# A change to a kernel

A Trainium2 kernel in raw Bass. Each change is traced through the code before it is run; then its result is given, and at the end why.

## The inputs

From the reference program:

~~~python
D_MODEL = 1024
BATCH = 1
SEQ = 256
DEPTH = 2
N_MIXERS = 2
HEAD_DIM = 64
N_HEADS = D_MODEL // HEAD_DIM
N_RWKV = (DEPTH + 1) // 2
N_MOBA = DEPTH // 2
DECAY_LORA = max(32, int(round(1.8 * D_MODEL ** 0.5 / 32)) * 32)
AAA_LORA = max(32, int(round(1.8 * D_MODEL ** 0.5 / 32)) * 32)
GATE_LORA = max(32, int(round(0.6 * D_MODEL ** 0.8 / 32)) * 32)
GN_EPS = HEAD_DIM * 1e-5
MOBA_BLOCK = 256
MOBA_TOPK = 3
Q_CHUNK = 128
ROPE_THETA = 10000.0
D_FF = -(-8 * D_MODEL // (3 * 256)) * 256
ALPHA = (2 * DEPTH) ** 0.25
BETA = (8 * DEPTH) ** -0.25
LN_EPS = 1e-5
DEPTH_2 = 1
N_MEM = 256
D_MIX = D_MODEL
ML_HEADS = 4
ML_DH = D_MIX // 2 // ML_HEADS
ML_W = ML_HEADS * ML_DH
ML_CHUNK = 64
CONV_W = 4
FX_HEADS = 8
FX_DH = (D_MIX - ML_W) // FX_HEADS
FX_W = FX_HEADS * FX_DH
Q_BLOCK = 128
X_HEADS = 4
X_DH = D_MODEL // X_HEADS
D_FF_2 = 4 * D_MODEL
EPS = 1e-6
IN_SIZES = (2 * ML_W, ML_W, ML_W, ML_HEADS, ML_HEADS, FX_W, FX_W, FX_W, FX_HEADS)
def setup_inputs(seed=0):
    out = dict(first_inputs(seed))
    for name, value in second_inputs(seed + 1).items():
        if name != "x":
            out[name + "_2"] = value
    return out
def setup_inputs(seed=0):
    import zlib
    import numpy as np
    out = dict(_drawn_inputs(seed))
    spreads = {}
    factors = {'rwkv_w1': 7.351,
     'rwkv_w2': 7.217,
     'rwkv_a0': 5.047,
     'rwkv_k_k': 7.266,
     'rwkv_k_a': 4.284,
     'rwkv_gn_g': 4.895,
     'rwkv_gn_b': 7.794,
     'ml_conv_b_2': 8.0,
     'ml_b_i_2': 64.0,
     'ml_b_f_2': 31.176,
     'fx_b_f_2': 26.648,
     'ln_x_2': 5.053,
     'ln_mem_2': 3.577}
    for name, (base, spread) in spreads.items():
        noise = np.random.default_rng([zlib.crc32(name.encode()), seed]).standard_normal(out[name].shape)
        drawn = base * np.exp(spread * noise) if base else spread * noise
        out[name] = __import__('jax').numpy.asarray(drawn.astype(out[name].dtype))
    for name, factor in factors.items():
        out[name] = (out[name] * factor).astype(out[name].dtype)
    return out
~~~

## The kernel

This version passes the check below. Parts that the changes do not touch are left out, as marked.

~~~python
from contextlib import ExitStack
import numpy as np
import concourse.bass as bass
from concourse import mybir
F32 = mybir.dt.float32
F32R = mybir.dt.float32r
ALU = mybir.AluOpType
ACT = mybir.ActivationFunctionType
AX_X = mybir.AxisListType.X
P = 128
T = 256
TT = T // P
C = 1024
KT = C // P
HD = 64
NEG = -1.0e30
SLAB = 2048
RAW = 3
WS = 3
# ... lines 20 to 25 left out
GLORA = 160
# ... lines 27 to 120 left out
    at, out = 0, {}
# ... lines 122 to 126 left out
def over(ap, n):
    return ap.unsqueeze(1).broadcast_to([ap.shape[0], n, ap.shape[1]])
def along(ap, n):
    return ap.unsqueeze(2).broadcast_to([ap.shape[0], ap.shape[1], n])
def build(nc, d, out, upto=99):
    plan, first = weight_plan()
    n_slabs = len(plan)
    with ExitStack() as ctx:
        def sb(name, shape, dt=F32, where=None):
            return (where or ctx).enter_context(nc.sbuf_tensor(name, shape, dt))
        def sem(name):
            return ctx.enter_context(nc.semaphore(name))
        ps = ctx.enter_context(nc.psum_tensor("ps", [P, 8, 512], F32))
        w_raw = sb("w_raw", [P, RAW, SLAB])
        w_hi = sb("w_hi", [P, WS, SLAB], F32R)
        w_lo = sb("w_lo", [P, WS, SLAB], F32R)
        x_tm = sb("x_tm", [P, TT, C])
        mix_hi = sb("mix_hi", [P, KT, T], F32R)
        mix_lo = sb("mix_lo", [P, KT, T], F32R)
# ... lines 146 to 160 left out
        with ExitStack() as a_rw:
            ar = sb("ar", [P, KT, TT, 2, P], where=a_rw)
# ... lines 163 to 168 left out
            sw, av, kk = (sb(n, [P, 16, P], where=a_rw) for n in ("sw", "av", "kk"))
            sig_g = sb("sig_g", [P, T], where=a_rw)
            sig_g2 = sb("sig_g2", [GLORA - P, T], where=a_rw)
            with ExitStack() as a:
# ... lines 173 to 176 left out
                mixed = sb("mixed", [P, 2, KT, T], where=a)
# ... lines 178 to 180 left out
            g1 = x_tm[:, :, :].rearrange("p t c -> p (t c)")[:, 0:KT * GLORA].rearrange("p (k n) -> p k n", k=KT)
            with ExitStack() as a:
# ... lines 183 to 193 left out
                y_last = sb("y_last", [P, TT * 4, HD], where=a)
                u_m = sb("u_m", [P, 256], where=a)
                sa_m = sb("sa_m", [P, TT, 256], where=a)
                state = sb("state", [P, 2, HD], where=a)
# ... lines 198 to 200 left out
                ymean, yvar, minus_half, yrs, last_mean, last_var, last_sd, last_rs = (sb(n, [P, TT * 4], where=a) for n in (
                    "ymean", "yvar", "minus_half", "yrs", "last_mean", "last_var", "last_sd", "last_rs"))
# ... lines 203 to 208 stand in the diff
            akrk_m = (x_tm[:, :, :].rearrange("p t (h s c) -> p t h s c", h=4, s=2), akrk_b)
        def rc(name, lo=0, n=None):
            at, m = cols_r[name]
            return rw_c[:, at + lo:at + (n or m)]
# ... lines 213 to 262 left out
        raw_loaded = [sem(f"raw_loaded{i}") for i in range(RAW)]
        hi_done, lo_done, slab_done = sem("hi_done"), sem("lo_done"), sem("slab_done")
        dve_step, act_step, pool_step = sem("dve_step"), sem("act_step"), sem("pool_step")
        consts_loaded, par_loaded, x_loaded, xt_loaded = (
            sem("consts_loaded"), sem("par_loaded"), sem("x_loaded"), [sem("xt_loaded0"), sem("xt_loaded1")])
        lora1_loaded, lora2_loaded = sem("lora1_loaded"), sem("lora2_loaded")
        out_stored = sem("out_stored")
        eps_set = sem("eps_set")
        def wait_slab(eng, i, r=0, per=0):
            eng.wait_ge(lo_done, i + 1 + r * per)
# ... lines 273 to 275 left out
        pe_step = sem("pe_step")
        HEADS = [0, 2, 1, 3]
        mixed_ready = sem("mixed_ready")
        mix_hi_done, mix_lo_done = sem("mix_hi_done"), sem("mix_lo_done")
        lora1_mm, lora1_out = sem("lora1_mm"), sem("lora1_out")
        proj_taken = sem("proj_taken")
        chain_ready, chain_taken = sem("chain_ready"), sem("chain_taken")
        side_ready, side_act, side_dve = sem("side_ready"), sem("side_act"), sem("side_dve")
        kk2_ready, rkr_ready, cum_ready, exp_done, prep_ready, nt_ready = (
# ... lines 285 to 290 stand in the diff
        gate_lora_loaded, kmod_ready, kk_ready, a_ready, ymean_ready, ysq_ready = (
            sem(n) for n in ("gate_lora_loaded", "kmod_ready", "kk_ready", "a_ready", "ymean_ready",
                             "ysq_ready"))
        (C_U0, C_SA0, C_V0, C_SB0, C_ST, C_Y0, C_U1, C_SA1, C_V1, C_SB1, C_Y1) = range(11)
        CHAIN = (C_U0, C_SA0, C_V0, C_SB0, C_ST, C_U1, C_SA1, C_V1, C_SB1, C_Y0, C_Y1)
        LAST_CHAIN = (C_U0, C_SA0, C_V0, C_SB0, C_ST, C_Y0, C_U1, C_SA1, C_V1, C_SB1, C_Y1)
        chain_at = lambda g, k: len(CHAIN) * g + (CHAIN if g < 3 else LAST_CHAIN).index(k)
        (S_W, S_A, S_KK, S_BON, S_BK, S_AB, S_NT, S_BA0, S_KA0, S_BA1, S_KA1, S_G, S_YT, S_YU) = range(14)
# ... lines 299 to 304 stand in the diff
        def chain_steps(g, slot):
            return [(g - 1, k) for k in CHAIN_SLOTS[slot]] if g and slot < len(CHAIN_SLOTS) else []
        def side_steps(g, slot):
            steps = [(g - 2 if k == S_YT else g - 1 if k in OF_LAST else g, k) for k in SIDE_SLOTS[slot]]
            return [(n, k) for n, k in steps if 0 <= n < 4]
# ... lines 310 to 317 stand in the diff
        side_bank = lambda n: 6 + n % 2
        def wait_side(eng, n):
# ... lines 320 to 327 stand in the diff
                             "xlo_ready", "xtm_ready"))
        gain_loaded = sem("gain_loaded")
        ffn_act, ffn_taken, hid_hi_done, hid_ready = (
            sem(n) for n in ("ffn_act", "ffn_taken", "hid_hi_done", "hid_ready"))
        p_taken = sem("p_taken")
        late_loaded = sem("late_loaded")
        rot_ready, rope_done, scores_ready, masked_ready, exp_ready, p_ready, pt_ready, pt_taken = (
            sem(n) for n in ("rot_ready", "rope_done", "scores_ready", "masked_ready", "exp_ready", "p_ready",
                             "pt_ready", "pt_taken"))
        o_ready, o_taken, o_lo_done = sem("o_ready"), sem("o_taken"), sem("o_lo_done")
        conv_ready, silu_ready, gate_mm, gate_abs, gate_ln, gate_rows, gate_tr, gate_cols, em_ready = (
            sem(n) for n in ("conv_ready", "silu_ready", "gate_mm", "gate_abs", "gate_ln", "gate_rows", "gate_tr",
                             "gate_cols", "em_ready"))
        row_ready, row_taken, w_ready, ml_var, ml_sd, ml_ready, ml_tr, ml_fm = (
            sem(n) for n in ("row_ready", "row_taken", "w_ready", "ml_var", "ml_sd", "ml_ready", "ml_tr", "ml_fm"))
        bank_done = sem("bank_done")
        rstd_ready, xn0_ready, xn_act, xn_dve = sem("rstd_ready"), sem("xn0_ready"), sem("xn_act"), sem("xn_dve")
        mem_loaded, final_ready = sem("mem_loaded"), sem("final_ready")
# ... lines 346 to 382 left out
        def _(sp):
            def load_g(g):
                at = slice(256 * g, 256 * g + 256)
                for dst, src in ((g2, d["g2"][0:P]), (g2b, d["g2"][P:GLORA])):
                    sp.dma_start(dst[:, :], src[:, at]).then_inc(gate_lora_loaded, 16)
                if g:
                    sp.wait_ge(y_ready, g)
                for dst, src in ((gn_g, d["gn_g"]), (gn_b, d["gn_b"])):
                    sp.dma_start(dst[:, :], src[:, at].partition_broadcast(P)).then_inc(gn_loaded, 16)
            sp.dma_start(par[:, :], d["params"]).then_inc(par_loaded, 16)
            for n, k in enumerate((slice(0, KT // 2), slice(KT // 2, KT))):
                sp.dma_start(xt[:, k, :], d["xT"][:, k]).then_inc(xt_loaded[n], 16)
            def load(i, r=0, per=0):
                if i >= RAW:
                    wait_slab(sp, i - RAW, r, per)
                src = d["weights"][i + r * per] if per else d["weights"][i]
# ... lines 399 to 405 stand in the diff
                    load_g(0)
                if i == 16:
                    for g in range(1, 4):
                        sp.wait_ge(side_ready, side_at(g - 1, S_G) + 1)
                        if g == 3:
                            sp.wait_ge(chain_ready, chain_at(2, C_Y1) + 1)
                            sp.dma_start(x_tm[:, :, :], d["x"]).then_inc(x_loaded, 16)
# ... lines 413 to 420 left out
        def _(act):
            link = chain(act, act_step)
            def hi(i, r=0, per=0):
                if i >= n_slabs:
                    return
                act.wait_ge(raw_loaded[i % RAW], 16 * (i // RAW + 1) + r * (16 * per // RAW))
                if i >= WS:
                    act.wait_ge(slab_done, i - WS + 1 + r * per)
                nc.scalar.copy(w_hi[:, i % WS, :], w_raw[:, i % RAW, :]).then_inc(hi_done, 1)
            def take_proj(i):
                act.wait_ge(slab_done, i + 1)
                n, g = i // 4, i % 4
                if n == 2:
                    nc.scalar.copy(v_tm[:, :, 256 * g:256 * g + 256],
                                   ps[:, v_bank(i), :].rearrange("p (a b) -> p a b", a=2)).then_inc(proj_taken, 1)
                else:
                    dst = (r_fm, k_fm)[n]
                    nc.scalar.copy(dst[:, 4 * g:4 * g + 4, :],
                                   ps[:, i % 4, :].rearrange("p (a b) -> p a b", a=4)).then_inc(proj_taken, 1)
                hi(i + WS)
            def mix_high(q, dst, k=slice(0, KT)):
                act.wait_ge(mixed_ready, q + 1 + (k.stop == KT))
                nc.scalar.copy(dst[:, k, :], mixed[:, q % 2, k, :]).then_inc(mix_hi_done, 1)
# ... lines 444 to 448 left out
            nc.scalar.dma_start(g1[:, :, :], d["g1"]).then_inc(lora1_loaded, 16)
# ... lines 450 to 458 left out
            act.wait_ge(lora1_mm, 1)
            nc.scalar.activation(lora_wa[0:LORA, :], ps[0:LORA, 4, 0:T], ACT.Tanh)
            nc.scalar.copy(lora_wa[LORA:2 * LORA, :], ps[LORA:2 * LORA, 4, 0:T]).then_inc(lora1_out, 1)
# ... lines 462 to 468 left out
            def side(g, k):
                n = side_at(g, k)
                act.wait_ge(side_ready, n + 1)
# ... lines 472 to 477 stand in the diff
                    ins = nc.scalar.activation(k_squared[:, at, :], k_fm[:, at, :], ACT.Square,
                                               scale=pcol("rwkv_k_k", 2 * g + m))
                ins.then_inc(kk2_ready, 1)
            def exponentials(g):
                act.wait_ge(cum_ready, g + 1)
                if g:
                    act.wait_ge(prep_ready, g)
                    act.wait_ge(a_ready, g)
# ... lines 486 to 489 left out
            def side_step(g, k):
                z = side(g, k)
                if k in (S_W, S_A):
                    name, dst = (("rwkv_w0", sw), ("rwkv_a0", av))[k == S_A]
                    for m in range(2):
                        ins = nc.scalar.activation(dst[:, 4 * g + 2 * m:4 * g + 2 * m + 2, :], z[:, T * m:T * m + T].rearrange(
                            "p (t c) -> p t c", t=2), ACT.Sigmoid, bias=pcol(name, 2 * g + m))
                elif k == S_KK:
                    ins = nc.scalar.activation(norm_k[:, 4 * g:4 * g + 4, :], z.rearrange("p (a b) -> p a b", a=4), ACT.Sqrt)
                elif k == S_BON:
                    ins = nc.scalar.copy(bon[:, g, :], z[:, 0:8])
# ... lines 501 to 513 stand in the diff
                z = chain_bank(g, k)
# ... lines 515 to 531 left out
            def take_near(g):
                n = side_at(g, S_NT)
                act.wait_ge(side_ready, n + 1)
                nc.scalar.copy(nt_m[:, :, :, :].rearrange("p t h c -> p (t h c)"), ps[:, side_bank(n), :]).then_inc(nt_ready, 1)
            def last_deviation(t):
                act.wait_ge(yvar_ready, 4 + t)
# ... lines 538 to 566 stand in the diff
                    for n, k in side_steps(g, slot):
                        if k not in BY_DVE:
# ... lines 569 to 574 stand in the diff
                if k == C_ST:
                    hi(first["rwkv_o"] + WS)
                elif k == C_U1:
                    last_deviation(0)
                elif k == C_SA1:
# ... lines 580 to 588 stand in the diff
            def norm_tokens(q, src):
                name, g_at, b_at, e, mean = NORMS[q]
                for t in range(TT):
                    if q == 5:
                        act.wait_ge(mem_loaded, 16)
                    else:
                        act.wait_ge(stat_ready, 2 * (q - (q > 5)) + t + 1)
                    if mean:
                        nc.scalar.activation(sd[:, t:t + 1], mv[:, t, 1:2], ACT.Sqrt, bias=eps_c[:, e:e + 1]).then_inc(sd_ready, 1)
                    else:
                        link(nc.scalar.activation(xn[:, t, :], src[:, t, :], ACT.Square, accum_out=square[:, t:t + 1]))
                        nc.scalar.activation(sd[:, t:t + 1], square[:, t:t + 1], ACT.Sqrt, scale=1.0 / C,
                                             bias=eps_c[:, e:e + 1]).then_inc(sd_ready, 1)
                    if q in (3, 8) or (t == 0 and not mean):
                        continue
                    act.wait_ge(rstd_ready, 2 * q + t + 1)
                    at = slice(0, 512) if t else slice(0, C)
                    if mean:
                        ins = nc.scalar.activation(xn[:, t, at], src[:, t, at], ACT.Identity, scale=rstd[:, t:t + 1],
                                                   bias=shift[:, t:t + 1])
                    else:
                        ins = nc.scalar.activation(xn[:, t, at], src[:, t, at], ACT.Copy, scale=rstd[:, t:t + 1])
                    ins.then_inc(xn_act if t else xn0_ready, 1)
# ... lines 612 to 623 left out
            def high_part(q, i):
                if i in (1, 2):
                    act.wait_ge(xfm_ready, 2 * FM_NORMS.index(q) + i)
# ... lines 627 to 632 stand in the diff
                feature_major(q, 3)
                high_part(q, 3)
# ... lines 635 to 643 left out
            def ffn(name):
                s0, n, h0, per, rounds = FFN[name]
                slabs = per * (2 if name == "ff2" else 3)
                def step(j, r=0):
                    up, down = ffn_slabs(name, j)
                    if j < n:
# ... lines 650 to 659 left out
                        nc.scalar.copy(hid_hi[:, j % 2, :], hid[:, j % 2, :]).then_inc(hid_hi_done, 1)
# ... lines 661 to 683 left out
            def take_pt(u, dst, n):
                act.wait_ge(pt_ready, u + 1)
                nc.scalar.copy(dst[:, u % 4, 0:n], ps[:, 4 + u % 4, 0:n]).then_inc(pt_taken, 1)
            def take_o(o, bank, o_sb, f2, ready=None):
# ... lines 688 to 690 left out
                z = ps[:, bank, :].rearrange("p (a b) -> p a b", a=2)
# ... lines 692 to 699 stand in the diff
            nc.scalar.dma_start(gate_w[:, :, :], d["gate_w"]).then_inc(late_loaded, 16)
# ... lines 701 to 879 left out
        def _(dve):
# ... lines 881 to 885 left out
            def lo(i, r=0, per=0):
                if i >= n_slabs:
                    return
                dve.wait_ge(hi_done, i + 1 + r * per)
                V.tensor_tensor(w_lo[:, i % WS, :], w_raw[:, i % RAW, :], w_hi[:, i % WS, :].bitcast(F32),
                                ALU.subtract).then_inc(lo_done, 1)
            def mix(q, ks=slice(0, KT)):
# ... lines 893 to 900 left out
                ins.then_inc(mixed_ready, 1)
            def mix_low(n, q, dst, high, k=slice(0, KT)):
                dve.wait_ge(mix_hi_done, n + 1 + (k.stop == KT))
                V.tensor_tensor(dst[:, k, :], mixed[:, q % 2, k, :], high[:, k, :].bitcast(F32),
                                ALU.subtract).then_inc(mix_lo_done, 1)
# ... lines 906 to 926 left out
            lo(7)
            dve.wait_ge(slab_done, 4)
# ... lines 929 to 935 stand in the diff
                ins = V.tensor_scalar(rk_sel[:, k, :], rc("headsel"), pcol("rwkv_r_k", k), None, ALU.mult)
            link(ins)
            flat = lambda t: t.rearrange("p a b -> p (a b)")
            def decays(g):
                k4 = slice(4 * g, 4 * g + 4)
                wait_side(dve, side_at(g, S_W))
                if g:
                    dve.wait_ge(exp_done, g)
                else:
                    dve.wait_ge(lora1_mm, 2)
# ... lines 946 to 951 left out
                V.tensor_tensor(cum[:, :, :], cum[:, :, :], along(smid[:, :], P), ALU.subtract).then_inc(cum_ready, 1)
            def modified_k(g):
                k4 = slice(4 * g, 4 * g + 4)
                wait_side(dve, side_at(g, S_A))
                if g:
                    dve.wait_ge(prep_ready, g)
# ... lines 958 to 962 left out
                V.scalar_tensor_tensor(kmod[:, :, :], kmod[:, :, :], 1.0, k_fm[:, k4, :], ALU.add, ALU.mult).then_inc(kmod_ready, 1)
            def normalized_k(g, m):
                at = slice(4 * g + 2 * m, 4 * g + 2 * m + 2)
                wait_side(dve, side_at(g, S_KK))
                link(V.tensor_scalar(norm_k[:, at, :], norm_k[:, at, :], 1e-12, None, ALU.max))
                link(V.reciprocal(norm_k[:, at, :], norm_k[:, at, :]))
                V.tensor_tensor(kk[:, at, :], kk[:, at, :], norm_k[:, at, :], ALU.mult).then_inc(kk_ready, 1)
            def a_tilde(g):
# ... lines 971 to 975 left out
                V.scalar_tensor_tensor(k_fm[:, k4, 1:P], kk[:, k4, 1:P], -1.0, e_pos[:, :, 0:P - 1],
                                       ALU.mult, ALU.mult).then_inc(a_ready, 1)
# ... lines 978 to 981 left out
            def y_variance(g):
                dve.wait_ge(ysq_ready, g + 1)
                V.tensor_reduce(yvar[:, :], y_sq[:, :, :], AX_X, ALU.add).then_inc(yvar_ready, 1)
# ... lines 985 to 993 stand in the diff
                link(V.tensor_reduce(mean, y, AX_X, ALU.add))
# ... lines 995 to 1000 stand in the diff
                dve.wait_ge(bonus_ready, 1)
                flat2 = y.rearrange("p h c -> p (h c)")
                link(V.tensor_tensor(flat2, flat2, e_neg[:, 2 * t:2 * t + 2, :].rearrange("p a c -> p (a c)"), ALU.mult))
                V.tensor_tensor(flat2, flat2, e_pos[:, 2 * t:2 * t + 2, :].rearrange("p a c -> p (a c)"), ALU.add)\
                 .then_inc(y_ready, 1)
            def take_scores(g):
                dd = dd_m[g % 2]
                n = side_at(g, S_AB)
                dve.wait_ge(side_ready, n + 1)
                V.tensor_tensor(dd[:, :, 0, :, :], ps[:, side_bank(n), :].rearrange("p (t h c) -> p t h c", t=TT, h=4),
                                rc("level0").unsqueeze(1).unsqueeze(1).broadcast_to([P, TT, 4, HB]), ALU.mult).then_inc(side_dve, 1)
                dve.wait_ge(nt_ready, g + 1)
                V.tensor_tensor(dd[:, :, 1, :, :], ps[:, side_bank(n + 1), :].rearrange("p (t h c) -> p t h c", t=TT, h=4),
                                rc("level0T").unsqueeze(1).unsqueeze(1).broadcast_to([P, TT, 4, HB]), ALU.mult).then_inc(side_dve, 1)
# ... lines 1015 to 1021 stand in the diff
                    dve.wait_ge(side_ready, n + q + 1)
# ... lines 1023 to 1027 left out
                    else:
                        flat2 = z.rearrange("p h s c -> p h (s c)")
                        ins = V.tensor_tensor(akrk_m[g % 2][:, t, at, :, :].rearrange("p h s c -> p h (s c)"), flat2,
                                              over(rc("strict", 0, 2 * P), 2), ALU.mult)
                    ins.then_inc(side_dve, 1)
# ... lines 1033 to 1039 stand in the diff
                    else:
# ... lines 1041 to 1066 stand in the diff
                    if slot == 4 and g > 1:
                        mix_out_low(g - 2)
# ... lines 1069 to 1075 left out
                    if g:
                        if slot == 6:
                            y_mean(g - 1)
# ... lines 1079 to 1089 stand in the diff
            def add_product(src, scale, t, n, last_slab, product, base=0):
                if t and n:
# ... lines 1092 to 1096 left out
            def norm_tokens(q, src, scale=None, last_slab=None, product=None):
                name, g_at, b_at, e, mean = NORMS[q]
                def add(t, n):
# ... lines 1100 to 1160 left out
            def norm(q, *how):
                norm_tokens(q, *how)
                feature_major(q, 1)
                low_part(q, 0)
                feature_major(q, 2)
                for i in range(1, 4):
                    low_part(q, i)
# ... lines 1168 to 1175 left out
            def ffn(name):
                s0, n, h0, per, rounds = FFN[name]
                slabs = per * (2 if name == "ff2" else 3)
                def step(j, r=0):
                    up, down = ffn_slabs(name, j)
                    if j < n:
# ... lines 1182 to 1194 left out
                        V.tensor_tensor(hid_lo[:, j % 2, :], hid[:, j % 2, :], hid_hi[:, j % 2, :].bitcast(F32),
                                        ALU.subtract).then_inc(hid_ready, 1)
# ... lines 1197 to 1222 left out
            def out_low(o, o_sb, f2):
                dve.wait_ge(o_taken, o + 1)
                V.tensor_tensor(mix_lo[:, f2, :], o_sb[:, :, :], mix_hi[:, f2, :].bitcast(F32),
# ... lines 1226 to 1234 stand in the diff
            norm(1, x_tm, ALPHA, first["ffn0"] + 32, 2)
            after(first["ffn0"] + 32)
            dve.wait_ge(late_loaded, 80)
            cos, sin = rope_c[:, 0:T], rope_c[:, T:2 * T]
            def rope(g, n):
# ... lines 1240 to 1245 left out
                V.tensor_tensor(dst[:, :, :], dst[:, :, :], rt[:, :, :], ALU.add).then_inc(rope_done, 1)
# ... lines 1247 to 1423 left out
        def _(pe):
# ... lines 1425 to 1464 left out
            mm = nc.tensor.matmul
            fence = chain(pe, pe_step)
# ... lines 1467 to 1483 left out
            def head(h):
                return slice(HD * (h % 2), HD * (h % 2) + HD), h // 2
            def halves_of(h):
                return slice(HB * h, HB * h + HB)
            def side_step(g, k):
# ... lines 1489 to 1510 left out
                elif k in PAIRS:
                    t, src = int(k in (S_BA1, S_KA1)), b_t if k in (S_BA0, S_BA1) else k_t
                    both = (z, free_side(n + 1))
# ... lines 1514 to 1520 left out
                else:
                    pe.wait_ge(y_ready, g + 1 + (k == S_YU))
# ... lines 1523 to 1527 left out
            def decay_and_rate(g):
                n = side_at(g, S_W)
                both = (free_side(n), free_side(n + 1))
                for m in range(2):
                    for q, z in enumerate(both):
                        f = slice(LORA * q, LORA * q + LORA)
                        last = mm(z[:, T * m:T * m + T], wa2[f, 256 * g + P * m:256 * g + P * m + P], lora_wa[f, :],
                                  start=True, stop=True)
# ... lines 1536 to 1541 stand in the diff
                for phase in range(2):
                    for t in range(TT):
                        for m in range(2):
                            for hf in range(2):
                                for z, q in ((ab, phase), (nt, 1 - phase)):
                                    f, s = slice(HD * q, HD * q + HD), 2 * q + m
                                    at = slice(256 * t + HB * s, 256 * t + HB * s + HB)
                                    b_h, a_h = b_t[f, 2 * m + t, halves_of(hf)], ar[f, 2 * g + m, t, 0, halves_of(hf)]
                                    if z is ab:
                                        ab_last = mm(z[halves_of(hf), at], b_h, a_h, start=True, stop=True)
                                    else:
                                        nt_last = mm(z[halves_of(hf), at], a_h, b_h, start=True, stop=True)
                    if phase == 0:
# ... lines 1555 to 1583 stand in the diff
                elif k in (C_V0, C_V1):
                    pe.wait_ge(chain_taken, chain_at(g, k))
                    for s, h in enumerate(HEADS):
                        last = mm(z[HB:P, HD * h:HD * h + HD], off_g[:, t, s, :], sa_m[0:HB, t, HD * h:HD * h + HD],
                                  start=False, stop=s == 3)
                elif k == C_ST:
                    pe.wait_ge(chain_taken, chain_at(g, k))
                    for h in range(4):
                        q, m = head(h)
                        o = z[q, HD * m:HD * m + HD]
                        mm(o, bk_tm[:, 0, m, q], sa_m[:, 0, HD * h:HD * h + HD], start=True, stop=False)
# ... lines 1595 to 1613 stand in the diff
                pe.wait_ge(proj_taken, i - 3)
                wide_fm(i, mix_hi, mix_lo, i % 4)
                if i == 4:
# ... lines 1617 to 1649 stand in the diff
                                for f in (halves_of(0), halves_of(1)):
                                    last = mm(ps[f, 2 + 2 * t, at], nt_m[f, t, h], dd[f, t, 0, h], start=True, stop=True)
# ... lines 1652 to 1658 left out
                        last.then_inc(inv_ready[t], 1)
                        for step in links[t:t + 1]:
# ... lines 1661 to 1666 stand in the diff
                f, c = tok(t), slice(512 * n, 512 * n + 512)
# ... lines 1668 to 1674 left out
            units = [(i, t, n) for i in range(3) for t in range(TT) for n in range(2)]
# ... lines 1676 to 1682 stand in the diff
                chain_step(3, k)
            side_step(3, S_G)
            out_unit(*units[7])
            chain_step(3, C_V1)
            side_step(2, S_YT)
            chain_step(3, C_SB1)
# ... lines 1689 to 1698 stand in the diff
            def transposes(q):
# ... lines 1700 to 1955 left out
    for which, names in CONST_SETS.items():
# ... lines 1957 to 1969 left out
~~~

## The check

Each version is built for the chip and then run in the instruction-level simulator with its race detector on. The run must end, and the outputs must be finite and agree with the reference within bounds. A version can fail by a data race, a semaphore race, a deadlock, NaN or inf, wrong values, a read of memory that it has not written, or a refusal by the build. The simulator fills memory that was never written with NaN and refuses most reads of bytes that still belong to an earlier tile. The race detector takes semaphore waits and drains, with what follows from them, as order. Queue order serves between TensorE's matmuls and transposes, except in the row-tile case below; on another engine it does not order a compute instruction's write after an earlier compute instruction's read, whatever the distance. It also counts as data races, when nothing orders them, two engines on one PSUM bank and 32-partition quadrant, reads included; two matmuls from different row tiles of one tiling mode into one bank and quadrant; and two Pool instructions in which different Q7 cores both read or both write the same 16 partitions, the cores being counted from each operand's start partition. A wait on an engine's compute instruction covers its earlier compute instructions. Most reads of SBUF or PSUM bytes last written under another tensor's name are refused, padding included.

## Change 1, to the kernel above

~~~diff
--- before.py
+++ after.py
@@ -203,6 +203,7 @@
             g_sb, y_sq, y_fm, y_sb = (w_raw[:, RAW - 1, 512 * n:512 * n + 512].rearrange("p (a b) -> p a b", a=m)
                                 for n, m in ((0, TT), (1, TT * 4), (2, 2), (3, TT * 4)))
             y_last_sq = cum[:, :, :].rearrange("p a (b c) -> p (a b) c", c=HD)
+            y_last_fm = kk[:, 0:4, :].rearrange("p (a b) c -> p a (b c)", a=2)
             g_last = kmod[:, :, :].rearrange("p (t a) c -> p t (a c)", t=TT)
             k_squared = rb[:, :, :, :, :].rearrange("p n t h c -> p (n t h) c")
             norm_k = akrk_b[:, :, :, :, :].rearrange("p t h s c -> p (t h s) c")
@@ -285,6 +286,7 @@
             sem(n) for n in ("kk2_ready", "rkr_ready", "cum_ready", "exp_done", "prep_ready", "nt_ready"))
         inv_ready = [sem(f"inv_ready{t}") for t in range(TT)]
         inv_taken = [sem(f"inv_taken{t}") for t in range(TT)]
+        near_taken = [sem(f"near_taken{t}") for t in range(TT)]
         yvar_ready, ysd_ready, y_ready, rwkv_lo_done = (
             sem(n) for n in ("yvar_ready", "ysd_ready", "y_ready", "rwkv_lo_done"))
         bonus_ready, gn_loaded = sem("bonus_ready"), sem("gn_loaded")
@@ -299,6 +301,7 @@
         PAIRS = (S_BA0, S_KA0, S_BA1, S_KA1)
         BY_DVE = (S_AB, S_NT) + PAIRS
         SLOTS = 2 * (NL - 1)
+        NEAR_SLOT = SLOTS - 2
         OF_LAST = (S_BK, S_G)
         CHAIN_SLOTS = [(C_U0, C_SA0), (C_V0, C_SB0), (C_ST, C_U1), (C_SA1, C_V1), (C_SB1, C_Y0), (C_Y1,)]
         SIDE_SLOTS = [(S_BK,), (S_BA0,), (S_KA0,), (S_YT,), (S_BA1,), (S_G,), (S_KA1,), (S_BON,), (), ()]
@@ -310,8 +313,9 @@
         def v_bank(i):
             return 2 + i % 2
         side_order = []
-        for n, k in [(g, k) for g in range(4) for k in (S_W, S_A)] + [(g, S_KK) for g in range(4)] + [
-                x for g in range(4) for x in [(g, S_AB), (g, S_NT)] + [y for slot in range(SLOTS) for y in side_steps(g, slot)]] + [
+        for n, k in [(g, k) for g in range(4) for k in (S_W, S_A)] + [(g, S_KK) for g in range(4)] + [(0, S_AB), (0, S_NT)] + [
+                x for g in range(4) for slot in range(SLOTS) for x in side_steps(g, slot) + (
+                    [(g + 1, S_AB), (g + 1, S_NT)] if slot == NEAR_SLOT and g < 3 else [])] + [
                 (3, S_BK), (3, S_G), (2, S_YT), (3, S_YT), (3, S_YU)]:
             side_order += [(n, k)] * (2 if k in PAIRS else 1)
         side_at = lambda g, k: side_order.index((g, k))
@@ -320,8 +324,6 @@
             by_dve = side_order[n][1] in BY_DVE
             count = sum((k in BY_DVE) == by_dve for _, k in side_order[:n + 1])
             eng.wait_ge(side_dve if by_dve else side_act, count)
-        INV = 1 + SLOTS
-        INVR = SLOTS
         MIXES = [("r", 0), ("k", 2), ("w", 1), ("a", 4), ("v", 3), ("g", 5)]
         stat_ready, sd_ready, xn_ready, tr_ready, xfm_ready, xhi_ready, xlo_ready, xtm_ready = (
             sem(n) for n in ("stat_ready", "sd_ready", "xn_ready", "tr_ready", "xfm_ready", "xhi_ready",
@@ -399,7 +401,7 @@
                 sp.dma_start(w_raw[:, i % RAW, :], src).then_inc(raw_loaded[i % RAW], 16)
             for i in range(18):
                 if i == 17:
-                    sp.wait_ge(rwkv_lo_done, 5)
+                    sp.wait_ge(rwkv_lo_done, 3)
                 load(i)
                 if i == 11:
                     sp.wait_ge(lora1_mm, 2)
@@ -472,6 +474,7 @@
                 return ps[:, side_bank(n), :]
             def squares(g):
                 act.wait_ge(lora1_mm, 2)
+                act.wait_ge(proj_taken, 5 + g)
                 for m in range(2):
                     at = slice(4 * g + 2 * m, 4 * g + 2 * m + 2)
                     nc.scalar.activation(kk[:, at, :], k_fm[:, at, :], ACT.Copy, scale=pcol("rwkv_k_k", 2 * g + m))
@@ -501,13 +504,15 @@
                 elif k == S_BK:
                     ins = nc.scalar.copy(bk_tm[:, :, :, :].rearrange("p a b c -> p (a b c)"), z)
                 elif k == S_G:
+                    if g == 0:
+                        act.wait_ge(lo_done, 15)
                     ins = nc.scalar.copy((g_sb if g < 3 else g_last)[:, :, :], z.rearrange("p (a b) -> p a b", a=2))
                 else:
                     f = slice(0, T) if g < 3 else tok(int(k == S_YU))
                     z = z.rearrange("p (a b) -> p a b", a=2)[:, :, f]
                     if g:
                         act.wait_ge(rwkv_lo_done, g)
-                    nc.scalar.copy(y_fm[:, :, f], z)
+                    nc.scalar.copy((y_fm if g < 3 else y_last_fm)[:, :, f], z)
                     ins = nc.scalar.copy(mix_hi[:, 2 * g:2 * g + 2, f], z)
                 ins.then_inc(side_act, 1)
             def chain_step(g, k):
@@ -538,29 +543,32 @@
                 at = slice(4 * t, 4 * t + 4)
                 nc.scalar.activation(last_sd[:, at], last_var[:, at], ACT.Sqrt, bias=eps_c[:, 1:2], scale=1.0 / HD)\
                  .then_inc(ysd_ready, 1)
-            for g in range(4):
+            for g in range(2):
                 side_step(g, S_W)
                 side_step(g, S_A)
-                if g < 3:
-                    take_proj(5 + g)
+            take_proj(5)
+            for g in range(2, 4):
+                side_step(g, S_W)
+                side_step(g, S_A)
             act.wait_ge(lora1_mm, 2)
             nc.scalar.activation(sig_g[:, :], ps[:, 5, 0:T], ACT.Sigmoid)
             nc.scalar.activation(sig_g2[:, :], ps[0:GLORA - P, 5, T:2 * T], ACT.Sigmoid).then_inc(lora1_out, 1)
             squares(0)
             squares(1)
-            take_proj(8)
+            take_proj(6)
             side_step(0, S_KK)
             side_step(1, S_KK)
             squares(2)
+            take_proj(7)
+            side_step(2, S_KK)
             squares(3)
-            take_proj(9)
-            side_step(2, S_KK)
+            take_proj(8)
             side_step(3, S_KK)
             exponentials(0)
-            take_proj(10)
-            take_proj(11)
+            for i in range(9, 12):
+                take_proj(i)
+            take_near(0)
             for g in range(4):
-                take_near(g)
                 for slot in range(SLOTS):
                     for n, k in chain_steps(g, slot):
                         chain_step(n, k)
@@ -569,6 +577,8 @@
                             side_step(n, k)
                     if slot == 3 and g < 3:
                         exponentials(g + 1)
+                    elif slot == NEAR_SLOT and g < 3:
+                        take_near(g + 1)
             side_step(3, S_BK)
             for k in LAST_CHAIN:
                 chain_step(3, k)
@@ -580,9 +590,10 @@
                     side_step(3, S_G)
                 elif k == C_V1:
                     side_step(2, S_YT)
+                elif k == C_SB1:
+                    hi(first["rwkv_o"] + 1 + WS)
             side_step(3, S_YT)
             last_deviation(1)
-            hi(first["rwkv_o"] + 1 + WS)
             side_step(3, S_YU)
             def after(i, r=0, per=0):
                 hi(i + WS, r, per)
@@ -627,6 +638,8 @@
                 nc.scalar.copy(x_hi[:, 2 * i:2 * i + 2, :], x_fm[:, 2 * i:2 * i + 2, :]).then_inc(xhi_ready, 1)
             def norm(q, src):
                 norm_tokens(q, src)
+                feature_parts(q)
+            def feature_parts(q):
                 feature_major(q, 0)
                 for i in range(3):
                     high_part(q, i)
@@ -692,8 +705,9 @@
                 nc.scalar.copy(o_sb[:, :, :], z)
                 nc.scalar.copy(mix_hi[:, f2, :], z).then_inc(o_taken, 1)
             load_gain("mix", 0, 0)
+            norm_tokens(0, x_tm)
             after(first["rwkv_o"] + 2)
-            norm(0, x_tm)
+            feature_parts(0)
             after(first["rwkv_o"] + 3)
             nc.scalar.dma_start(rope_c[:, :], d["const_rope"]).then_inc(late_loaded, 16)
             nc.scalar.dma_start(gsel[:, :], d["const_gates"]).then_inc(late_loaded, 16)
@@ -929,7 +943,6 @@
             mix_low(2, 4, rx_lo, rx_hi)
             mix(5)
             lo(8)
-            lo(9)
             dve.wait_ge(consts_loaded, 32)
             dve.wait_ge(par_loaded, 16)
             for k in range(KT):
@@ -985,9 +998,9 @@
             def mix_out_low(g, k=S_YT):
                 wait_side(dve, side_at(g, k))
                 f = slice(0, T) if g < 3 else tok(int(k == S_YU))
-                V.tensor_tensor(mix_lo[:, 2 * g:2 * g + 2, f], y_fm[:, :, f], mix_hi[:, 2 * g:2 * g + 2, f].bitcast(F32),
+                V.tensor_tensor(mix_lo[:, 2 * g:2 * g + 2, f], (y_fm if g < 3 else y_last_fm)[:, :, f], mix_hi[:, 2 * g:2 * g + 2, f].bitcast(F32),
                                 ALU.subtract).then_inc(rwkv_lo_done, 1)
-            def last_outputs(t):
+            def last_statistics(t):
                 at = slice(4 * t, 4 * t + 4)
                 y, mean, y2 = y_last[:, at, :], last_mean[:, at], y_last_sq[:, at, :]
                 dve.wait_ge(chain_taken, chain_at(3, (C_Y0, C_Y1)[t]) + 1)
@@ -995,6 +1008,9 @@
                 link(V.scalar_tensor_tensor(y, along(mean, HD), -1.0 / HD, y, ALU.mult, ALU.add))
                 link(V.tensor_tensor(y2, y, y, ALU.mult))
                 V.tensor_reduce(last_var[:, at], y2, AX_X, ALU.add).then_inc(yvar_ready, 1)
+            def last_outputs(t):
+                at = slice(4 * t, 4 * t + 4)
+                y = y_last[:, at, :]
                 dve.wait_ge(ysd_ready, 1 + t)
                 link(V.reciprocal(last_rs[:, at], last_sd[:, at]))
                 link(V.tensor_tensor(y, y, along(last_rs[:, at], HD), ALU.mult))
@@ -1015,7 +1031,7 @@
                 wait_side(dve, n + 1)
                 for t in range(TT):
                     eight = dd[:, t, :, :, :].rearrange("p d h c -> p (d h) c")
-                    V.tensor_tensor(eight, eight, over(rc("ident_h"), 8), ALU.add).then_inc(inv_taken[t], 1)
+                    V.tensor_tensor(eight, eight, over(rc("ident_h"), 8), ALU.add).then_inc(near_taken[t], 1)
             def take_pair(g, k):
                 t, n = int(k in (S_BA1, S_KA1)), side_at(g, k)
                 for q in range(2):
@@ -1033,7 +1049,7 @@
             def take_half_level(g, slot):
                 n, dd = slot // 2 + 1, dd_m[g % 2]
                 for t in range(TT):
-                    dve.wait_ge(inv_ready[t], INVR * g + slot + 1)
+                    dve.wait_ge(inv_ready[t], SLOTS * g + slot + 1)
                     if slot % 2 == 0:
                         V.tensor_tensor(w_m[:, t], ps[:, 2 + 2 * t, 0:256].rearrange("p (h c) -> p h c", h=4),
                                         over(rc(f"level{n}"), 4), ALU.mult).then_inc(inv_taken[t], 1)
@@ -1041,26 +1057,36 @@
                         both = slice(0, 1 if n == NL - 1 else 2)
                         z = ps[:, 3 + 2 * t, :].rearrange("p (d h c) -> p d h c", d=2, h=4)
                         V.tensor_tensor(dd[:, t, both], z[:, both], dd[:, t, both], ALU.add).then_inc(inv_taken[t], 1)
+            def lo_quarter(i, q):
+                at = slice(512 * q, 512 * q + 512)
+                dve.wait_ge(hi_done, i + 1)
+                ins = V.tensor_tensor(w_lo[:, i % WS, at], w_raw[:, i % RAW, at], w_hi[:, i % WS, at].bitcast(F32), ALU.subtract)
+                if q == 3:
+                    ins.then_inc(lo_done, 1)
             decays(0)
             modified_k(0)
+            lo(9)
+            for g in range(2):
+                for m in range(2):
+                    normalized_k(g, m)
             lo(10)
+            for m in range(2):
+                normalized_k(2, m)
             lo(11)
-            for m in range(2):
-                normalized_k(0, m)
-            for m in range(2):
-                normalized_k(1, m)
-            lo(12)
             a_tilde(0)
             for m in range(2):
-                normalized_k(2, m)
-            lo(13)
-            for m in range(2):
                 normalized_k(3, m)
-            lo(14)
+            lo(12)
+            take_scores(0)
             for g in range(4):
-                take_scores(g)
                 for slot in range(SLOTS):
+                    if slot == SLOTS - 1 and g < 3:
+                        take_scores(g + 1)
                     take_half_level(g, slot)
+                    if g == 0 and slot < 4:
+                        lo_quarter(13, slot)
+                    if g == 0 and 5 <= slot < 9:
+                        lo_quarter(14, slot - 5)
                     for n, k in side_steps(g, slot):
                         if k in PAIRS:
                             take_pair(n, k)
@@ -1079,11 +1105,13 @@
                         elif slot == 8:
                             y_variance(g - 1)
             lo(first["rwkv_o"] + WS)
+            last_statistics(0)
             last_outputs(0)
             mix_out_low(2)
+            lo(first["rwkv_o"] + 1 + WS)
+            last_statistics(1)
+            mix_out_low(3)
             last_outputs(1)
-            mix_out_low(3)
-            lo(first["rwkv_o"] + 1 + WS)
             mix_out_low(3, S_YU)
             def after(i, r=0, per=0):
                 lo(i + WS, r, per)
@@ -1226,9 +1254,9 @@
                                 ALU.subtract).then_inc(o_lo_done, 1)
             def causal_mask(u, t, c0, c1):
                 return causal[:, c0:c1]
-            after(first["rwkv_o"] + 2)
             dve.wait_ge(x_loaded, 16)
             norm(0, x_tm, ALPHA, first["rwkv_o"] + 3, 1)
+            after(first["rwkv_o"] + 2)
             after(first["rwkv_o"] + 3)
             ffn("ffn0")
             dve.wait_ge(xtm_ready, 2)
@@ -1536,6 +1564,8 @@
                         if m:
                             last.then_inc(side_ready, 1)
             def near_scores(g):
+                pe.wait_ge(a_ready, g + 1)
+                pe.wait_ge(prep_ready, g + 1)
                 n = side_at(g, S_AB)
                 ab, nt = free_side(n), free_side(n + 1)
                 b_t = av[:, 4 * g:4 * g + 4, :]
@@ -1555,29 +1585,33 @@
                         fence(nt_last)
                 ab_last.then_inc(side_ready, 1)
                 nt_last.then_inc(side_ready, 1)
+            def from_state(g, part, z):
+                for s, h in enumerate(HEADS):
+                    q, m = head(h)
+                    if s == 2:
+                        fence(last)
+                    for f in (halves_of(0), halves_of(1)):
+                        last = mm(z[f, HD * h:HD * h + HD], ar[q, 2 * g + m, 1, part, f], state[q, m, :], start=s == 0, stop=False)
+                return last
             def chain_step(g, k):
                 z = chain_bank(g, k)
                 dd, rb_g, akrk_g, off_g = dd_m[g % 2], rb[:, g % 2], akrk_m[g % 2], off_m[g % 2]
                 v = lambda t, h: v_tm[:, t, 256 * g + HD * h:256 * g + HD * h + HD]
                 t = int(k in (C_U1, C_SA1, C_V1, C_SB1))
+                both = (halves_of(0), halves_of(1))
                 if k in (C_U0, C_U1):
                     if t:
                         pe.wait_ge(chain_taken, chain_at(g, C_ST) + 1)
+                        last = from_state(g, 0, z)
+                        fence(last)
                     for s, h in enumerate(HEADS):
-                        q, m = head(h)
-                        at = slice(HD * h, HD * h + HD)
-                        if t:
-                            if s == 2:
-                                fence(last)
-                            for f in (halves_of(0), halves_of(1)):
-                                mm(z[f, at], ar[q, 2 * g + m, t, 0, f], state[q, m, :], start=f.start == 0 or s == 0, stop=False)
-                        for f in (halves_of(1), halves_of(0)):
-                            last = mm(z[f, at], akrk_g[:, t, s, 0, f], v(t, h), start=not t and (f.start == 0 or s == 0),
-                                      stop=f.start == 0)
+                        for f in both:
+                            last = mm(z[f, HD * h:HD * h + HD], akrk_g[:, t, s, 0, f], v(t, h), start=not t and s == 0,
+                                      stop=f.start == 0 and s == 3)
                 elif k in (C_SA0, C_SA1, C_SB0, C_SB1):
                     half = halves_of(int(k in (C_SB0, C_SB1)))
                     pe.wait_ge(chain_taken, chain_at(g, k))
-                    pe.wait_ge(inv_taken[t], INV * (g + 1))
+                    pe.wait_ge(inv_taken[t], SLOTS * (g + 1))
                     for s, h in enumerate(HEADS):
                         last = mm(z[half, HD * h:HD * h + HD], dd[half, t, 0, s, :], u_m[half, HD * h:HD * h + HD],
                                   start=True, stop=True)
@@ -1595,19 +1629,17 @@
                         last = mm(o, bk_tm[:, 1, m, q], v(0, h), start=False, stop=True)
                 else:
                     t = int(k == C_Y1)
+                    if t:
+                        last = from_state(g, 1, z)
+                        fence(last)
+                    for s, h in enumerate(HEADS):
+                        for f in both:
+                            last = mm(z[f, HD * h:HD * h + HD], akrk_g[:, t, s, 1, f], v(t, h), start=not t and s == 0, stop=False)
                     pe.wait_ge(chain_taken, chain_at(g, (C_SB0, C_SB1)[t]) + 1)
                     for s, h in enumerate(HEADS):
-                        q, m = head(h)
-                        at = slice(HD * h, HD * h + HD)
-                        if t:
-                            if s == 2:
-                                fence(last)
-                            for f in (halves_of(0), halves_of(1)):
-                                mm(z[f, at], ar[q, 2 * g + m, t, 1, f], state[q, m, :], start=True, stop=False)
-                        for f in (halves_of(0), halves_of(1)):
-                            mm(z[f, at], rb_g[:, t, s, f], sa_m[:, t, at], start=not t, stop=False)
-                        for f in (halves_of(0), halves_of(1)):
-                            last = mm(z[f, at], akrk_g[:, t, s, 1, f], v(t, h), start=False, stop=True)
+                        for f in both:
+                            at = slice(HD * h, HD * h + HD)
+                            last = mm(z[f, at], rb_g[:, t, s, f], sa_m[:, t, at], start=False, stop=s == 3)
                 last.then_inc(chain_ready, 1)
             pe.wait_ge(mix_lo_done, 3)
             for i in range(4, 8):
@@ -1617,33 +1649,41 @@
                     pe.wait_ge(lora1_out, 1)
                     pe.wait_ge(lora2_loaded, 32)
                     pe.wait_ge(consts_loaded, 32)
-                decay_and_rate(i - 4)
-            pe.wait_ge(mixed_ready, 7)
-            for lo_c, hi_c, at in ((0, P, 0), (P, GLORA, T)):
-                for k in range(KT):
-                    last = mm(ps[0:hi_c - lo_c, 5, at:at + T], g1[:, k, lo_c:hi_c], mixed[:, 1, k, :], start=k == 0, stop=k == KT - 1)
-            last.then_inc(lora1_mm, 1)
+                    decay_and_rate(0)
+                    decay_and_rate(1)
+                elif i == 5:
+                    decay_and_rate(2)
+                    decay_and_rate(3)
+                    pe.wait_ge(mixed_ready, 7)
+                    for lo_c, hi_c, at in ((0, P, 0), (P, GLORA, T)):
+                        for k in range(KT):
+                            last = mm(ps[0:hi_c - lo_c, 5, at:at + T], g1[:, k, lo_c:hi_c], mixed[:, 1, k, :],
+                                      start=k == 0, stop=k == KT - 1)
+                    last.then_inc(lora1_mm, 1)
+                elif i == 6:
+                    side_step(0, S_KK)
+                    side_step(1, S_KK)
+                else:
+                    side_step(2, S_KK)
             pe.wait_ge(mix_lo_done, 4)
             for i in range(8, 12):
                 pe.wait_ge(proj_taken, i - 1)
                 wide_tm(i, rx_hi, rx_lo, v_bank(i))
-                if i < 10:
-                    side_step(2 * (i - 8), S_KK)
-                    side_step(2 * (i - 8) + 1, S_KK)
+                if i == 8:
+                    side_step(3, S_KK)
             pe.wait_ge(lora1_out, 2)
+            near_scores(0)
+            pe.wait_ge(proj_taken, 12)
             for g in range(4):
-                pe.wait_ge(a_ready, g + 1)
-                pe.wait_ge(prep_ready, g + 1)
-                if g == 0:
-                    pe.wait_ge(proj_taken, 12)
-                near_scores(g)
                 for slot in range(SLOTS):
                     n, dd = slot // 2 + 1, dd_m[g % 2]
                     links = chain_steps(g, slot)
                     for t in range(TT):
-                        pe.wait_ge(inv_taken[t], INV * g + 1 + slot)
                         if slot == 0:
+                            pe.wait_ge(near_taken[t], g + 1)
                             pe.wait_ge(nt_ready, g + 1)
+                        else:
+                            pe.wait_ge(inv_taken[t], SLOTS * g + slot)
                         for h in range(4):
                             at = slice(HB * h, HB * h + HB)
                             if slot % 2 == 0:
@@ -1661,6 +1701,8 @@
                             chain_step(*step)
                     for m, k in side_steps(g, slot):
                         side_step(m, k)
+                    if slot == NEAR_SLOT and g < 3:
+                        near_scores(g + 1)
             def out_unit(i, t, n):
                 wait_slab(pe, first["rwkv_o"] + i)
                 wh, wl = wview(w_hi, first["rwkv_o"] + i, "tall"), wview(w_lo, first["rwkv_o"] + i, "tall")
@@ -1676,7 +1718,7 @@
             side_step(3, S_BK)
             chain_step(3, C_U0)
             for t in range(TT):
-                pe.wait_ge(inv_taken[t], INV * 4)
+                pe.wait_ge(inv_taken[t], SLOTS * 4)
             pe.wait_ge(rwkv_lo_done, 2)
             for k, unit in zip((C_SA0, C_V0, C_SB0, C_ST, C_Y0, C_U1, C_SA1), units):
                 out_unit(*unit)
@@ -1689,10 +1731,12 @@
             pe.wait_ge(rwkv_lo_done, 3)
             out_unit(*units[8])
             chain_step(3, C_Y1)
+            side_step(3, S_YT)
             for unit in units[9:]:
                 out_unit(*unit)
-            for t, k in enumerate((S_YT, S_YU)):
-                side_step(3, k)
+            for t in range(TT):
+                if t:
+                    side_step(3, S_YU)
                 pe.wait_ge(rwkv_lo_done, 4 + t)
                 for n in range(2):
                     out_unit(3, t, n)
~~~

### Trace

1. The diff in order.
 - `y_last_fm` is a new view of `kk[:, 0:4, :]`.
 - `near_taken[t]` is new. `INV`/`INVR` go, and counts become `SLOTS*g + ...`. `NEAR_SLOT = SLOTS - 2`.
 - `side_order` puts (g+1, S_AB/S_NT) after the side steps of slot NEAR_SLOT.
 - SP: the slab 17 load waits `rwkv_lo_done` 3 instead of 5.
 - ACT: `squares` waits `proj_taken` 5+g. S_G at g=0 waits `lo_done` 15. Group 3 uses `y_last_fm`. The projection and side order changes, `take_near` and `hi(first+1+WS)` move, and `norm_tokens(0)` precedes `after(first+2)`.
 - DVE: `lo(9)` to `lo(14)` move, the last two in quarters. `last_outputs` is split. `take_scores` moves. `after(first+2)` follows `norm(0)`.
 - PE: `near_scores` is one slot early. `from_state` is new. The U and Y accumulation flags change. Projections, S_KK and S_YT of group 3 move.

2. Constants. SIDE_SLOTS has 10 entries and SLOTS = 2*(NL-1). HB is 64 (`halves_of`, HB:P) and level0 covers blocks, so SLOTS = 10 fits NL = 6. NEAR_SLOT = 8, which has no side steps and no chain step.

3. Counts on `inv_taken[t]`. Formerly 11 per group (ident add plus 10 slots), now 10. PE at slot s>0 of group g waits 10g+s, the count after slot s-1 of group g. At slot 0 it waits `near_taken` g+1. Does slot 0 of g+1 need slot 9 of g to be taken, since bank 2+2t is rewritten? Bank 2+2t was read in slot 8. PE in slot 9 waited 10g+9, covering it. Bank 3+2t of slot 9 is rewritten in slot 1 of g+1, after wait 10(g+1)+1. This closes.

4. Side order against each engine. PE: near_scores(0); then per slot the inverse, chain and side steps; after slot 8, near_scores(g+1). DVE: take_scores(g+1) at the start of slot 9, before take_half_level 9; its last side steps are at slot 7 or before. ACT: take_near(g+1) at the end of slot 8. S_W/S_A order on PE is 0,1 at i=4 and 2,3 at i=5, with S_KK 0,1 at i=6, 2 at i=7 and 3 at i=8; all ascending. The tail on PE is S_BK, S_G, S_YT(2), S_YT(3), S_YU, the listed order.

5. Does near_scores(g+1) at slot 8 deadlock? It waits `a_ready` g+2 and `prep_ready` g+2. exponentials(g+1) runs on ACT at slot 3 and waits cum_ready g+2. The DVE places for decays are partly hidden, but formerly had to finish before slot 0 of g+1. DVE slot 9 begins with take_scores(g+1), so decays and a_tilde must be issued at slots 0 to 8; `y_variance` is in slot 8, and the visible y_mean is slot 6. The lines between are left out and cannot be judged.

6. dd double buffering. take_scores(g+1) writes dd_m[(g+1)%2] while PE uses dd_m[g%2] in slot 9. The other buffer was last read by chain steps of group g-1: C_SB1 at slot 4. DVE is past that by PE's later `side_ready`. akrk and off for g-1 end at C_Y1, slot 5. Closed. `nt_m`: is it rewritten while read? take_near(g+1) waits side_ready from near_scores(g+1), which PE issues after slot 8 of g. Closed by PE completion order, and DVE waits nt_ready.

7. `b_t = av[:, 4g:4g+4]` and `ar` are per group, so the early writes do not overwrite group g. e_pos and kmod are shared, and `prep_ready` guards them, for e_pos together with `a_ready`.

8. Weights. WS = RAW = 3. DVE lo(9) formerly preceded decays(0). decays(0) waits for S_W on ACT and `lora1_mm` 2. Now lo(9) comes after decays(0) and modified_k(0). Does lora1_mm 2 need lo(9)? PE issues it in i=5, before slabs 6 and 7. Needs are lo_done 6 and proj_taken 2; take_proj(5) is placed after S_W, S_A of 0,1. hi(8) follows take_proj(5). DVE lo(8) needs hi(8), slab_done 6. PE's i=5: wide_fm(5), then decay_and_rate(2,3), which needs free side banks from ACT side steps 1,2. ACT does take_proj(5) after steps 0,1 and then 2,3. No cycle.

9. Continue: ACT waits lora1_mm 2, sigmoids, squares(0) (proj_taken 5), squares(1) waits proj_taken 6. take_proj(5) is the sixth taking: count 6. squares(1) reads k_fm written by take_proj(5). Closes. take_proj(6) gives 7; squares(2) waits 7. take_proj(7) gives 8; squares(3) waits 8. PE i=6 needs slab 6 (lo(6)), proj_taken 3, then S_KK 0,1 need squares 0,1. ACT reaches take_proj(6) by slab_done 7, independent of S_KK. PE i=7 then needs slab 7 and proj_taken 4; S_KK 2 needs squares(2). ACT take_proj(7) waits slab_done 8 after S_KK 0,1. Fine. PE i=8: wait proj_taken 7, weights lo(8), mix. S_KK 3 after slab 8. ACT: S_KK 2, squares(3), take_proj(8), S_KK 3, exponentials(0).

10. DVE: decays(0), modified_k(0), lo(9) (hi(9) after take_proj(6)), normalized 0,1, lo(10) (hi(10) after take_proj(7)), normalized 2, lo(11) (hi(11) after take_proj(8)), a_tilde(0) waits exp_done 1. ACT exponentials(0) follows S_KK 3, which needs PE S_KK 3, i=8; lo(8) done. normalized 3, lo(12) after take_proj(9). PE 9 needs lo(9), PE 10 needs proj_taken 9. Fine. hi(13), hi(14) come from take_proj(10), (11). a_tilde overwrites k_fm, read by squares and modified_k(0). prep lines are hidden.

11. k_squared aliases rb[n], and norm_k aliases akrk_b. S_KK 3 reads norm_k region 12:16, and normalized(3) is done before take_scores(0). rb writes in take_pair(0) follow PE reads of k_squared. S_BA0 is slot 1, after near_scores(0). Fine.

12. g_sb aliases w_raw slot RAW-1 = 2. Slab 14 uses slot 14%3 = 2, read by DVE lo_quarter(14). S_G(0) is side slot 5 of group 1 (OF_LAST); its ACT wait `lo_done` 15 orders it. lo_quarter(14) ends at g=0 slot 8. y_sq (DVE) is used with g-1 later; y_sb by chain C_Y0 at ACT slot 4 of group 1. C_Y0 comes before S_G in slot 5: is y_sb written before lo_done 15 is observed? PE's side step for g=1 slot 0 needed near_taken 2, from DVE after slot 8's quarters. ACT take_near(1) alone does not imply it, but chain C_Y0 follows chain_ready after PE waits near_taken 2, issued after the quarter at slot 8. DVE completes those in order, and a wait on an instruction covers its earlier ones. Closed. hi(17), slot 2: raw slot 17 is loaded when rwkv_lo_done is 3. Three lo's: g=0,1,2. mix_out_low(2) is then done; g_sb, y_sq, y_fm, y_sb of groups 0..2 are all finished, since group 3 uses y_last, y_last_sq, g_last and now y_last_fm. ACT's y_fm copy of group 2 precedes it. Closed.

13. y_last_fm on kk[:, 0:4]: shape [P, 2, 2, P] to [P, 2, 256], f tok(t) 128 wide. kk[:, 0:4] readers are normalized_k(0), a_tilde(0), prep (0) and last PE's S_BON step of group 0, long before. But "bytes last written under another name": it is a view of kk, written by ACT first. ACT write after DVE reads of kk ordered through side_ready. Closed.

14. ACT and DVE tails. hi(first+1+WS): first["rwkv_o"] = 12, since proj slabs are 0..11; so hi(16) at C_SB1 waits slab_done 14. units[0..7] on PE cover slabs 12 and 13; units[7] is issued before C_V1. Unit 7 ends slab 13, so slab_done 14 arrives. hi(16) also needs raw 16, loaded once wait_slab(13) and g loads pass: SP at i=16 waits S_G(2) and chain C_Y1(2), met. hi(17) by after(14) needs load 17, which follows rwkv_lo_done 3. DVE mix_out_low(2) is before lo(16). Good. DVE order: last_statistics(0), last_outputs(0) (ysd_ready 1 at ACT C_U1), mix_out_low(2), lo(16), last_statistics(1) (Y1 taken by ACT), then mix_out_low(3), then last_outputs(1).

15. mix_out_low(3) waits S_YT(3) on ACT, which waits PE S_YT(3), `y_ready` 4+0. y_ready 4 comes from last_outputs(0). ACT copies then do last_deviation(1), needing yvar_ready 5 from last_statistics(1). No cycle: ACT waits S_YT(3) first, PE reaches it after C_Y1. PE Y1 precedes; units[8] wait rwkv_lo_done 3. Closed. ACT g=3 waits rwkv_lo_done 3: fine for S_YT, S_YU.

16. Accumulation of U. C_U0: start at s=0 for each f in both halves. z[f] with f = 0:64 and 64:128 are separate quadrants, so each start clears the whole 2 KiB bank for its quadrants. Later heads with start False overwrite where bits are clear. Per the Trainium skill's PSUM page this is the one-first-matmul idiom. But does the bank hold other live data? chain_bank is hidden; U, SA, V share... Formerly `start=... f.start==0 or s==0` meant for f=64:128 only s=0 and f=0:64 every head; now s=0 only. For 0:64 the s≥1 columns have clear bits after s=0's start. Closed. Then C_V adds to z[HB:P], start False, needing set bits from C_U, in place: upper-half stop is False until V's s==3. C_SA start=True on `half` of its own bank: if SA shared U's bank it would clear only 0:64 quadrants; upper half stays. C_SB starts 64:128 after V is taken. Same as before.

17. U1: from_state runs with start s==0 for both f, then fence, then akrk with start False everywhere. from_state switches q row groups at s==2; HEADS 0,2 have q = 0:64 rows, 1,3 have 64:128. A fence is between them and then before the K=128 matmuls, a wait on PE completion. `last` in from_state at s=2 is defined by s=1. Start at s=0 clears; heads s=1..3 overwrite where clear. Good.

18. Y. Y0: akrk with start s==0, then wait C_SB0, rb_g add with stop s==3. Y1: from_state, fence, akrk, rb. akrk_g and v are full K rows. Now the Y bank is started before waiting chain_taken of SB. Is the bank free? Previously Y waited chain_taken(SB)+1, covering all earlier takings in ACT order. Now from_state/akrk writes begin with no wait at all in this branch. In the ordinary CHAIN, Y0 follows SB1: PE's SB1 step waited chain_taken(g, SB1), meaning V1 taken; the SB1 result itself may still be read by ACT. If chain_bank puts Y0 in the same bank as SB1, this collides. With two chain banks (0 and 1) alternating by kind, is SB in U's bank or Y's? Banks 2 to 5 serve inverses and 6, 7 the side; bank 0, 1 remain. U accumulates until V, so U holds one; SA, SB are written while U lives, so they use the other. State C_ST and Y lie in one of them.

19. Concretely for Y0: V1's result was taken from U's bank, so U's bank is free at that point, and if Y uses it no collision occurs; SB's bank would be under ACT's read. For Y1 after Y0: if both Y0 and Y1 use one bank, Y1's from_state writes while ACT still reads Y0, unless something waits. In CHAIN Y0 (slot 4), Y1 (slot 5) with inverse waits between, and none of the visible waits names chain_taken of Y0. If banks alternate by chain position (chain_at parity), Y1 could fall opposite Y0, but position-alternation contradicts nothing for U,SA,V: V adds to U's bank at positions 0 and 2, SB at 3 with SA at 1, ST at 4, U1 5, SA1 6, V1 7, SB1 8, Y0 9, Y1 10. Parity places U0,V0 even; SA,SB odd; ST even; U1 odd, SA1 even, V1 odd, SB1 even, Y0 odd, Y1 even; next U0 at 11, odd. This fits, and each step waits the previous-but-one at least. Under it Y0 is opposite SB1, and Y1 is opposite Y0, whose own wait gave chain_taken(SB1)+1. U0 of the next group has no visible wait either in passing code. In LAST_CHAIN: ST 4, Y0 5, U1 6, SA1 7, V1 8, SB1 9, Y1 10. Y0 at odd shares with SB0 (position 3), already required taken by C_ST's wait chain_at(ST) = 4. Y1 at even is U1/V1's bank; SB1 waited V1 taken. Closed under parity.

20. Y1 reads state: state is written by ACT at C_ST, waited by U1. State of the next group is later. `akrk_g`, `v` reads in Y are ready since U did. In C_U1 part order covers. akrk part 1 is written with part 0.

21. norm(0): x_tm read by ACT `norm_tokens(0)` before after(14). DVE norm(0) precedes after(14): DVE add waits slab 15 (`first+3`) product; PE unit 3 needs lo(15) only, loaded before. hi(17)/lo(17) come later. ACT norm_tokens(0) waits stat_ready; DVE norm needs rstd, then xhi from feature_parts after ACT's hi(17). hi(17) waits slab_done 15, raw 17: ready. DVE lo(17) after norm: PE transposes do not need slab 17. Closed. xn aliases cannot be seen.

22. The remaining risk is Y's early start against the hidden `chain_bank`, plus hidden decay placement. Parity closes the first at C_SB1's `chain_taken` wait. No certain failure follows, so the forecast is a pass.

Verdict before the run: it passes the check (chance of passing: 66 in 100).

### Result

The version passed the check. It also gave the right result on a Trainium2 chip.

## Why change 1 passed

A near version failed with a data race:

~~~text
RaceCondition: Single-core race (core 0)
WRITE(w_raw) without proper synchronization with prior op READ(w_raw) which is DVE instruction #201, but this WRITE is only synchronized with DVE instructions through #194.
Prior Instruction I-2051 : DVE TensorTensor wait:S[hi_done]>=15 out=[dt.float32r@w_lo_set+4096:[[6144, 128], [1, 512]]] in=[dt.float32@w_raw_set+4096:[[6144, 128], [1, 512]], dt.float32@w_hi_set+4096:[[6144, 128], [1, 512]]] op=AluOpType.subtract 
Current Instruction I-376 : ACT TensorCopy wait:S[side_ready]>=33 out=[dt.float32@w_raw_set+4096:[[6144, 128], [1, 512]]] in=[dt.float32@ps_set+3072:[[4096, 128], [1, 512]]]  update:S[side_act]++1
~~~

From that version to this one:

~~~diff
--- before.py
+++ after.py
@@ -505,4 +505,6 @@
                     ins = nc.scalar.copy(bk_tm[:, :, :, :].rearrange("p a b c -> p (a b c)"), z)
                 elif k == S_G:
+                    if g == 0:
+                        act.wait_ge(lo_done, 15)
                     ins = nc.scalar.copy((g_sb if g < 3 else g_last)[:, :, :], z.rearrange("p (a b) -> p a b", a=2))
                 else:
@@ -1082,6 +1084,8 @@
                         take_scores(g + 1)
                     take_half_level(g, slot)
-                    if g < 2 and 5 <= slot < 9:
-                        lo_quarter(13 + g, slot - 5)
+                    if g == 0 and slot < 4:
+                        lo_quarter(13, slot)
+                    if g == 0 and 5 <= slot < 9:
+                        lo_quarter(14, slot - 5)
                     for n, k in side_steps(g, slot):
                         if k in PAIRS:
~~~

The place that could most easily have broken is the reuse of raw slab slot 2. `g_sb` is `w_raw[:, RAW - 1, 0:512]`, and slab 14 also lies in slot 14 % 3 = 2, so ACT's S_G copy of group 0 overwrites quarter 0 of slab 14. By `OF_LAST` that copy runs in loop trip g = 1, slot 5.

The near version issued `lo_quarter(13 + g, slot - 5)` for g < 2, so slab 14's quarters were read at g = 1, slots 5 to 8. The message shows this: a DVE subtract waiting `hi_done` 15 reads `w_raw_set+4096` (2 × 2048), 512 wide, and an ACT copy from PSUM writes the same bytes, ordered only through DVE #194 while the read is #201.

Now the quarters run at g = 0, slots 5 to 8, and ACT waits `act.wait_ge(lo_done, 15)`, incremented by quarter 3. By the code, PE's `near_taken` 2 wait, met after `take_scores(1)` at g = 0, slot 9, also puts the side and chain steps of loop trip g = 1 after those reads, `y_sb` included. The explicit wait may thus be redundant; either edit alone was not run. The deciding rule, from the task's checker description and the message, is that a write must be ordered after another engine's earlier read.

The trace in hindsight. The forecast was right. Step 12 decided it: slot 2, `lo_done` 15, and the `near_taken` 2 path that also covers `y_sb`.

Step 14 is false in "loaded once wait_slab(13) and g loads pass": in the SP loop `load(i)` stands before `if i == 16:`, so load 16 precedes the waits on S_G(2) and C_Y1(2); those precede load 17.

Step 19 is false in "whose own wait gave chain_taken(SB1)+1": Y0 waits `chain_at(g, (C_SB0, C_SB1)[t]) + 1` with t = 0, which is SB0. In `CHAIN` no printed chain wait before Y1's `from_state` covers the taking of SB1, so under the guessed parity, where Y1 shares SB1's bank, the visible waits do not close the case, and step 22's "Parity closes the first" falls with it. For the same reason step 18's "covering all earlier takings" is false for Y0, which follows SB1. Step 18 is also false in that SB is written while U lives: by its `chain_taken` wait, V has been taken by then. Step 11 is false in "S_KK 3 reads norm_k region 12:16": ACT's S_KK step writes that region, and DVE's `normalized_k` reads it.

Step 19's parity of `chain_bank`, step 5's placement of decays, and step 10's `exp_done` 1 in `a_tilde` rest on left-out lines or a guess. The pass shows no race or deadlock there, without confirming parity.

To carry over. When work that reads a weight slot is moved to later loop trips, list every view aliased onto that slot and check that each view's first write is ordered after the last moved read.
